# A change to a kernel

A Trainium2 kernel in raw Bass. Each change is traced through the code before it is run; then its result is given, and at the end why.

## The inputs

From the reference program:

~~~python
D_MODEL = 1024
BATCH = 1
SEQ = 1024
DEPTH = 2
HEAD_DIM = 64
BLOCK = 128
EPS = 1e-6
RET_HEADS = 4
RET_QK_DIM = 64
RET_V_DIM = 128
RET_CHUNK = 128
RET_THETA = 10000.0
DIL_HEADS = 8
DIL_PATTERNS = ((128, 1), (512, 4), (2048, 16))
SWA_Q_HEADS = 16
SWA_KV_HEADS = 4
SWA_WINDOW = 128
ROPE_THETA = 500000.0
ROPE_DIMS = HEAD_DIM // 4
D_FF = 4 * D_MODEL
EVEN_SPLITS = (RET_HEADS * RET_QK_DIM, RET_HEADS * RET_QK_DIM, RET_HEADS * RET_V_DIM, RET_HEADS * RET_V_DIM,
               DIL_HEADS * HEAD_DIM, DIL_HEADS * HEAD_DIM, DIL_HEADS * HEAD_DIM)
EVEN_IN = sum(EVEN_SPLITS)
EVEN_MIX = RET_HEADS * RET_V_DIM + DIL_HEADS * HEAD_DIM
SWA_SPLITS = (SWA_Q_HEADS * HEAD_DIM, SWA_KV_HEADS * HEAD_DIM, SWA_KV_HEADS * HEAD_DIM)
SWA_IN = sum(SWA_SPLITS)
SWA_MIX = SWA_Q_HEADS * HEAD_DIM
kernel_name = 'hybrid_retention_dilated_swa_block'
_drawn_inputs = setup_inputs
def setup_inputs(seed: int = 0) -> dict:
    key = jax.random.key(seed)
    ks = jax.random.split(key, 20)
    ne, no = (DEPTH + 1) // 2, DEPTH // 2
    f32 = jnp.float32
    def w(k, shape, fan_in):
        return jax.random.normal(k, shape, f32) * (fan_in ** -0.5)
    def gain(k, shape):
        return 1.0 + 0.05 * jax.random.normal(k, shape, f32)
    return {
        'x': jax.random.normal(ks[0], (BATCH, SEQ, D_MODEL), f32),
        'positions': jnp.broadcast_to(jnp.arange(SEQ, dtype=jnp.int32), (BATCH, SEQ)),
        'norm_mix': gain(ks[1], (DEPTH, D_MODEL)),
        'norm_mlp': gain(ks[2], (DEPTH, D_MODEL)),
        'mlp_w_up': w(ks[3], (DEPTH, D_MODEL, D_FF), D_MODEL),
        'mlp_w_down': w(ks[4], (DEPTH, D_FF, D_MODEL), D_FF),
        'hyb_w_in': w(ks[5], (ne, D_MODEL, EVEN_IN), D_MODEL),
        'hyb_w_out': w(ks[6], (ne, EVEN_MIX, D_MODEL), EVEN_MIX),
        'ret_gn_gain': gain(ks[7], (ne, RET_HEADS, RET_V_DIM)),
        'dil_q_gain': gain(ks[8], (ne, HEAD_DIM)),
        'dil_k_gain': gain(ks[9], (ne, HEAD_DIM)),
        'swa_w_qkv': w(ks[10], (no, D_MODEL, SWA_IN), D_MODEL),
        'swa_b_qkv': 0.02 * jax.random.normal(ks[11], (no, SWA_IN), f32),
        'swa_w_out': w(ks[12], (no, SWA_MIX, D_MODEL), SWA_MIX),
        'swa_q_gain': gain(ks[13], (no, HEAD_DIM)),
        'swa_k_gain': gain(ks[14], (no, HEAD_DIM)),
        'swa_sinks': 0.5 * jax.random.normal(ks[15], (no, SWA_Q_HEADS), f32),
    }
def setup_inputs(seed=0):
    import zlib
    import numpy as np
    out = dict(_drawn_inputs(seed))
    spreads = {}
    factors = {'dil_q_gain': 8.0,
     'dil_k_gain': 8.0,
     'swa_b_qkv': 4.686,
     'swa_q_gain': 8.0,
     'swa_k_gain': 8.0,
     'swa_sinks': 200.0}
    for name, (base, spread) in spreads.items():
        noise = np.random.default_rng([zlib.crc32(name.encode()), seed]).standard_normal(out[name].shape)
        drawn = base * np.exp(spread * noise) if base else spread * noise
        out[name] = __import__('jax').numpy.asarray(drawn.astype(out[name].dtype))
    for name, factor in factors.items():
        out[name] = (out[name] * factor).astype(out[name].dtype)
    return out
~~~

## The kernel

This version passes the check below. Parts that the changes do not touch are left out, as marked.

~~~python
import math
import concourse.bass as bass
from concourse import mybir
from contextlib import ExitStack
class Steps:
    def __init__(self, eng, sem):
        self.eng, self.sem, self.base, self.n = eng, sem, 0, 0
    def did(self, ins):
        ins.then_inc(self.sem, 1)
        self.n += 1
    def wait(self):
        self.eng.wait_ge(self.sem, self.base + self.n)
# ... lines 13 to 18 left out
def hybrid_trunk(nc, x_in, positions, norm_mix, norm_mlp, w_up, w_down, w_in, w_out0, gn_gain, dq_gain, dk_gain,
# ... lines 20 to 24 left out
    P = 128
    S, D = x_in.shape[1], x_in.shape[2]
    T = S // P
    KD = D // P
    FF = w_up.shape[2]
    EPS = 1e-6
    HD = 64
    W = 384
    RH, RV = 4, 128
    HALF_R, HALF_D = HD // 2, HD // 8
    NG = 4
    OUTW = (384, 384, 256)
    FC = 256
    NC = FF // FC
    BIG = 1e30
    QSCALE = -(HD ** -0.5)
    GEMM_BANKS, U_BANKS, D_BANKS = 2, 4, 4
    LG = [math.log1p(-(2.0 ** (-5.0 - h))) for h in range(RH)]
    N_DR, N_O0 = 0, NG * 2 * T
# ... lines 44 to 46 left out
    P_M0 = P_O0 + 12
    P_S = P_M0 + 4 * NC
    P_O1 = P_S + NG * 4
    P_M1 = P_O1 + 12
    KQ, KR = 3, 4
# ... lines 52 to 54 left out
    F_S = F_M0 + 2 * NC * 16
# ... lines 56 to 59 left out
    with ctx:
        def sb(name, shape, dt=f32):
            return ctx.enter_context(nc.sbuf_tensor(name, shape, dt))
        def ps(name, shape):
            return ctx.enter_context(nc.psum_tensor(name, shape, f32))
        def sem(name):
            return ctx.enter_context(nc.semaphore(name))
        hT_hi = sb("hT_hi", [P, KD, S], f32r)
        hT_lo = sb("hT_lo", [P, KD, S], f32r)
        W_hi = sb("W_hi", [P, 2, KD * W], f32r)
        W_lo = sb("W_lo", [P, 2, KD * W], f32r)
        raw = sb("raw", [P, 2, 1024])
        X = sb("X", [P, T, D])
        nlm = sb("nlm", [P, T * P])
        biasS = nlm[:, 0:2 * W].rearrange("p (g n) -> p g n", g=2)
        cosR = sb("cosR", [P, T, HALF_R])
        sinR = sb("sinR", [P, T, HALF_R])
        cosD = sb("cosD", [P, T, HALF_D])
        sinD = sb("sinD", [P, T, HALF_D])
        ident = sb("ident", [P, P])
        gainD = sb("gainD", [P, 4, HD])
        c1 = sb("c1", [P, 1024])
        decay = c1[:, 0:RH * P].rearrange("p (h q) -> p h q", h=RH)
        gnB = c1[:, RH * P:2 * RH * P]
        swm = c1[:, 0:2 * P]
        gainS = c1[:, 2 * P:2 * P + 5 * HD].rearrange("p (h d) -> p h d", h=5)
        sq = sb("sq", [P, 5 * HD])
        ropeA = sb("ropeA", [P, 5 * 16])
        ropeB = sb("ropeB", [P, 5 * 16])
        rA, rB = sq[:, 0:2 * HD], sq[:, 2 * HD:4 * HD]
        st = sb("st", [P, 128])
        neghalf = st[:, 0:8]
        ss = st[:, 8:16]
        rstd = st[:, 16:24]
# ... lines 94 to 102 left out
        bst = st[:, 92:98]
        bag = st[:, 98:102]
        A0 = (nc.sbuf_base + 31) // 32 * 32
        off = [A0]
        def at(name, shape, dt=f32):
            t = nc.alloc_sbuf_tensor_at(name, shape, dt, offset=off[0])
            off[0] += 4 * int(math.prod(shape[1:]))
            assert off[0] <= nc.sbuf_usable_end, (name, off[0])
            return t
        RING = 4
        G = at("G", [P, RING, W])
        V = at("V", [P, T, 2 * HD])
        QK = at("QK", [P, 2, W])
        kT = at("kT", [P, S])
        qT = at("qT", [P, 2, 2 * P])
        Pm = at("Pm", [P, 2, 1024])
        pT = at("pT", [P, 2, 1024])
# ... lines 120 to 122 left out
        re = at("re", [P, 2, RV])
        rQK = at("rQK", [P, 2, 2 * HD])
        rqT = at("rqT", [HD, 3, P])
        off[0] = A0
        a_hi, a_lo = [0, 0], [0, 0]
        a_hi[0], a_lo[0] = at("a_hi0", [P, 2, S], f32r), at("a_lo0", [P, 2, S], f32r)
        r2 = at("r2", [P, 2, 512])
        act1 = off[0]
        a_hi[1], a_lo[1] = at("a_hi1", [P, 2, S], f32r), at("a_lo1", [P, 2, S], f32r)
        trig = off[0]
        off[0] = act1
        xnA, gA, junkA = at("xnA", [P, 2, D]), at("gA", [P, D]), at("junkA", [P, D])
        off[0] = A0
        xnB, gB, junkB = at("xnB", [P, 2, D]), at("gB", [P, D]), at("junkB", [P, D])
        nbuf = [(xnA, gA, junkA), (xnA, gA, junkA), (xnB, gB, junkB), (xnA, gA, junkA)]
        off[0] = A0
        di, di4 = at("di", [P, T * P], i32), at("di4", [P, T * P], i32)
        df, t1, t2 = at("df", [P, T * P]), at("t1", [P, T * P]), at("t2", [P, T * P])
        assert off[0] <= act1
        off[0] = trig
        NA = HALF_R + HALF_D
        posi, posf = at("posi", [P, T], i32), at("posf", [P, T])
        invt, ang, nn = at("invt", [P, NA]), at("ang", [P, T, NA]), at("nn", [P, T, NA])
        tri, dq = at("tri", [P, P]), at("dq", [P, P + 3])
# ... lines 147 to 153 left out
        d_out = [tp[:, 0:512], tp[:, 512:1024], o_ps[:, :], qt[:, :]]
# ... lines 155 to 159 left out
        w_ready = sem("w_ready")
# ... lines 161 to 164 left out
        g_full = sem("g_full")
        spilled, stored = sem("spilled"), sem("stored")
# ... lines 167 to 171 left out
        gemm_done, gemm_evac = sem("gemm_done"), sem("gemm_evac")
# ... lines 173 to 179 left out
        u_done, u_evac, a_sq, a_hi_done, a_ready, d_done, d_evac = [
            sem(n) for n in ("u_done", "u_evac", "a_sq", "a_hi_done", "a_ready", "d_done", "d_evac")]
# ... lines 182 to 185 left out
            eng.wait_ge(phase, 4 * k)
        def unit(n):
            return n // (2 * T), n % (2 * T) // 2, n % 2
# ... lines 189 to 195 stand in the diff
            def free(first, p):
                if not (isinstance(first, int) and first + p < 2):
                    sp.wait_ge(w_ready, first + p - 1)
            def rows(w, p, n):
                return w.rearrange("(d q) n -> q d n", q=P)[:, n * p:n * (p + 1), :]
            def runs(w, parts, first):
                for p in range(4):
                    free(first, p)
                    dst = raw[:, p % 2, 0:2 * W].rearrange("q (d n) -> q d n", d=2)
                    for c, n, start in parts:
                        sp.dma_start(dst[:, :, c:c + n], rows(w, p, 2)[:, :, bass.ds(start, n)]).then_inc(raw_full[p % 2], 16)
# ... lines 207 to 225 left out
            def load_up(l, c, first):
                for p in range(2):
                    free(first, p)
                    sp.dma_start(raw[:, p, :].rearrange("q (d n) -> q d n", d=4),
                                 rows(w_up[l], p, 4)[:, :, bass.ds(c * FC, FC)]).then_inc(raw_full[p], 16)
            def load_down(l, c, first):
                src = w_down[l].rearrange("(c q) n -> q c n", q=P)
                for p in range(2):
                    free(first, p)
                    sp.dma_start(raw[:, p, :].rearrange("q (o n) -> q o n", o=1),
# ... lines 236 to 243 stand in the diff
                load_down(l, NC - 1, first + PD_LAST)
            def bcast(v, n):
                return v.rearrange("(o n) -> o n", o=1).to_broadcast([P, n])
            xt = x_in[0].rearrange("(t q) d -> q t d", q=P)
            sp.dma_start(X[:, 0, :], xt[:, 0, :]).then_inc(x_full[0], 16)
            sp.dma_start(gA[:, :], bcast(norm_mix[0], D)).then_inc(g_full, 16)
            for i in range(1, T):
                sp.dma_start(X[:, i, :], xt[:, i, :]).then_inc(x_full[i], 16)
# ... lines 252 to 260 left out
            for g in (2, 3):
                sp.wait_ge(gemm_evac, N_S + (g - 1) * T + GEMM_BANKS)
                b, dst = b_qkv[0], biasS[:, g % 2, :]
                sp.dma_start(dst[:, 0:4 * HD], bcast(b[g * 4 * HD:(g + 1) * 4 * HD], 4 * HD)).then_inc(bias_in, 16)
                for n in range(2):
                    first = D + (n * 4 + g) * HD
                    sp.dma_start(dst[:, (4 + n) * HD:(5 + n) * HD], bcast(b[first:first + HD], HD)).then_inc(bias_in, 16)
                load_S(g, P_S + 4 * g)
            load_out(w_out1[0], P_O1)
# ... lines 270 to 276 stand in the diff
        def _(pe):
            mm = nc.tensor.matmul
            def three(o, a, b, first, last):
                mm(o, a[0], b[0], start=first, stop=False)
                mm(o, a[0], b[1], start=False, stop=False)
                return mm(o, a[1], b[0], start=False, stop=last)
            def tile_T(src, i, k, side):
                b = nt_out[side][i % 2]
                if i >= 2:
                    pe.wait_ge(ht_ready, k + i - 1)
                for d in range(KD):
                    last = nc.tensor.transpose(b[:, d * P:(d + 1) * P], src[:, d * P:(d + 1) * P], ident[:, :])
                last.then_inc(nt_done, 1)
            def norm_T(m, i, k, side):
                pe.wait_ge(xn_ready, m * T + i + 1)
                tile_T(nbuf[m][0][:, i % 2, :], i, k, side)
            def gemm_steps(n, slot, i, width, piece, k):
                o = gp[:, i % 2, 0:width]
                pe.wait_ge(gemm_evac, n + 1)
                pe.wait_ge(ht_ready, k + i + 1)
                for d in range(KD):
                    if i == 0 and d % 2 == 0:
                        pe.wait_ge(w_ready, piece + d // 2 + 1)
                    c = slice(i * P, (i + 1) * P)
                    w = slice(d * width, (d + 1) * width)
                    last = three(o, (hT_hi[:, d, c], hT_lo[:, d, c]), (W_hi[:, slot, w], W_lo[:, slot, w]),
                                 d == 0, d == KD - 1)
                    if d == KD - 1:
                        last.then_inc(gemm_done, 1)
# ... lines 306 to 309 left out
            def scores(kind, n, u0):
# ... lines 311 to 315 left out
                if kind == "D":
                    r = slice(HD * j, HD * (j + 1))
                    for c in range(0, (a + 1) * P, 512):
                        e = min(c + 512, (a + 1) * P)
                        last = mm(sc[:, c:e], qT[r, a % 2, 0:P], kT[r, c:e], start=True, stop=True)
                else:
                    k0 = max(a - 1, 0) * P
                    for e in range(2):
                        r = slice(HD * e, HD * (e + 1))
                        last = mm(sc[:, e * 512:e * 512 + (a + 1) * P - k0], qT[r, a % 2, j * P:(j + 1) * P],
                                  kT[r, k0:(a + 1) * P], start=True, stop=True)
                last.then_inc(s_done, 1)
# ... lines 328 to 332 left out
            def trans(kind, n, u0):
# ... lines 334 to 337 left out
                for c, to, _, _ in blocks(kind, a):
                    last = nc.tensor.transpose(tp[:, to:to + P], Pm[:, j, c:c + P], ident[:, :])
                last.then_inc(tp_done, 1)
            def values(kind, n, u0):
# ... lines 342 to 348 left out
                for m, (_, to, c, e) in enumerate(bl):
                    last = mm(o_ps[:, e * HD:(e + 1) * HD], pT[:, j, to:to + P], V[:, c, v0:v0 + HD],
                              start=(m == 0 or bl[m - 1][3] != e), stop=(m == len(bl) - 1 or bl[m + 1][3] != e))
                last.then_inc(pv_done, 1)
            def heads_T(kind, t, a0):
                pe.wait_ge(qk_ready, a0 + t + 1)
                for m in range(2 if kind == "D" else 3):
                    last = nc.tensor.transpose(qt[:, m * P:(m + 1) * P], QK[:, t % 2, m * P:(m + 1) * P], ident[:, :])
                last.then_inc(qt_done, 1)
            def ret_T(r, n):
# ... lines 359 to 361 left out
                for m, src in enumerate((q, k, qx)):
                    last = nc.tensor.transpose(qt[0:HD, m * P:(m + 1) * P], src, ident[:, :])
                last.then_inc(r_qt, 1)
# ... lines 365 to 371 left out
            def ret_values(r, n):
# ... lines 373 to 376 left out
                last = mm(o, rsT[:, :], G[:, r % RING, 2 * HD:2 * HD + RV], start=True, stop=(r == 0))
                if r >= 1:
                    pe.wait_ge(r_R, n)
                    last = mm(o, rqT[:, 2, :], rR[:, r % 2, :], start=False, stop=True)
                last.then_inc(r_o, 1)
# ... lines 382 to 417 left out
            def up(m, c, su, piece, k, middle=None):
                pe.wait_ge(w_ready, piece + 2)
                for sh in range(2):
                    pe.wait_ge(ht_ready, k + T // 2 * (sh + 1))
                    for ft in range(2):
                        o = u_out[2 * sh + ft]
                        pe.wait_ge(u_evac, m * 4 * NC + 4 * c + 2 * sh + ft + 1)
                        for d in range(KD):
                            w = slice(d * FC + ft * P, d * FC + (ft + 1) * P)
                            r = slice(sh * 512, (sh + 1) * 512)
# ... lines 428 to 462 stand in the diff
            pe.wait_ge(pool_step, SETUP_ID)
            for i in range(T):
                norm_T(0, i, 0, 0)
            with pe.Fori(0, NG) as g:
                mix_slots("D", N_DR + g * 2 * T, g * 2 * T, g * T, (0, 1), (P_DR + 8 * g, P_DR + 8 * g + 4), 0, g, 2 * T + 2)
            barrier(pe, PH_DR)
            out_proj(N_O0, (0, 1, 0), P_O0, T, 1)
# ... lines 470 to 478 stand in the diff
                mix_slots("S", N_S + q * 2 * T, U_S + q * 4 * T, A_S + q * 2 * T, (1, 0), (P_S + 8 * q, P_S + 8 * q + 4),
                          3 * T, 0, 2 * T + 3)
            barrier(pe, PH_S)
            out_proj(N_O1, (1, 0, 1), P_O1, 4 * T, 3)
            mlp(1, P_M1, 0, 5 * T, N_O1 + 3 * T, lambda: last_norms(3, 5 * T), None)
        @block.scalar
        def _(act):
            A = nc.scalar.activation
            step = Steps(act, act_step)
            def split_hi(p, slot, width, full, rows=2):
                act.wait_ge(raw_full[p % 2], full)
                n = rows * width
                A(W_hi[:, slot, n * p:n * (p + 1)], raw[:, p % 2, 0:n], ACT.Copy).then_inc(w_hi, 1)
            def square(m, i):
                n = m * T + i
                if n >= 1:
                    act.wait_ge(ss_ready, n)
                A(nbuf[m][2][:, :], X[:, i, :], ACT.Square, accum_out=ss[:, i:i + 1]).then_inc(ss_ready, 1)
            def copy_T(i, k, side):
                act.wait_ge(nt_done, k + i + 1)
                A(hT_hi[:, :, i * P:(i + 1) * P], nt_out[side][i % 2].rearrange("p (d c) -> p d c", d=KD),
                  ACT.Copy).then_inc(ht_hi, 1)
            def mix_slots(kind, n0, u0, a0, slots, full, g, last_slot):
                units = 2 * T if kind == "D" else 4 * T
                for t in range(last_slot):
                    r = t - T - 1
                    for j in range(2):
                        if j == 0 and 1 <= t <= 2 * T and kind == "D":
# ... lines 507 to 509 left out
                            A(G[:, (t - 1) % RING, :], gp[:, (t - 1) % 2, 0:W], ACT.Copy).then_inc(gemm_evac, 1)
                            if 0 <= r:
                                act.wait_ge(gemm_evac, n0 + t + GEMM_BANKS)
                                A(re[:, r % 2, :], G[:, (t - 1) % RING, 2 * HD + RV:W], ACT.Exp, scale=-1.0).then_inc(r_exp, 1)
                        if j == 0 and 0 <= t - 1 < units // 2:
                            H = 4 if kind == "D" else 5
                            act.wait_ge(gemm_evac, n0 + t + GEMM_BANKS)
# ... lines 517 to 523 left out
                        if 0 <= n - 1 < units:
                            _, a, _ = unit(n - 1)
# ... lines 526 to 530 left out
                        if 0 <= n < units:
                            _, a, _ = unit(n)
# ... lines 533 to 538 left out
                            else:
                                z0 = 2 * (n % 4)
                                A(es[:, z0:z0 + 2], es[:, z0:z0 + 2], ACT.Exp)
                                for e in range(2):
                                    z = slice(z0 + e, z0 + e + 1)
                                    last = A(Pm[:, j, e * 256:e * 256 + w], Pm[:, j, e * 256:e * 256 + w], ACT.Exp,
                                             scale=-1.0, bias=negm[:, z], accum_out=den[:, z])
                                last.then_inc(p_ready, 1)
# ... lines 547 to 559 left out
            def gain_load(dst, v):
                act.dma_start(dst[:, :], v.rearrange("(o n) -> o n", o=1).to_broadcast([P, D])).then_inc(g_full, 16)
            def out_proj(n0, slots, F, k, m, xsrc, FM):
                for i in range(T):
                    copy_T(i, k, 0)
                    act.dma_start(X[:, i, :], xsrc[:, i, :]).then_inc(x_full[i], 16)
# ... lines 566 to 568 left out
                for p in range(4):
                    split_hi(p, slots[2], OUTW[2], F + 32 * (KQ + 1) + 16 * (p // 2 + 1))
                act.wait_ge(gemm_done, n0 + 2 * T)
                for p in range(2):
                    split_hi(p, slots[1], FC, FM + 16, 4)
                for i in range(T + 2):
                    if i < T:
                        act.wait_ge(gemm_evac, n0 + 2 * T + i + 1 + GEMM_BANKS)
# ... lines 577 to 588 stand in the diff
                        n = m * 4 * NC + 4 * c + 2 * sh + ft
                        act.wait_ge(u_done, n + 1)
                        if not (isinstance(n, int) and n < 2):
                            act.wait_ge(a_ready, n - 1)
# ... lines 593 to 613 stand in the diff
                          allow_slow_non_contiguous=True).then_inc(pos_in, 16)
            for n in range(2):
                act.dma_start(gainD[:, n, :], bc(dq_gain[0], HD)).then_inc(const_in, 16)
# ... lines 617 to 620 left out
            for h in range(RH):
# ... lines 622 to 624 left out
                last = A(cdec[:, h:h + 1], dq[:, P + 2:P + 3], ACT.Exp, scale=LG[h])
# ... lines 626 to 645 left out
            for n in range(4):
                act.dma_start(gainS[:, n, :], bc(sq_gain[0], HD)).then_inc(c1_in, 16)
            act.dma_start(gainS[:, 4, :], bc(sk_gain[0], HD)).then_inc(c1_in, 16)
            for g in range(2):
                act.dma_start(biasS[:, g, 0:4 * HD], bc(b_qkv[0, g * 4 * HD:(g + 1) * 4 * HD], 4 * HD)).then_inc(bias_in, 16)
                for n in range(2):
                    first = D + (n * 4 + g) * HD
                    act.dma_start(biasS[:, g, (4 + n) * HD:(5 + n) * HD], bc(b_qkv[0, first:first + HD], HD)).then_inc(bias_in, 16)
            xt = x_in[0].rearrange("(t q) d -> q t d", q=P)
            spill = x_spill.rearrange("(t q) d -> q t d", q=P)
# ... lines 656 to 670 stand in the diff
                           lambda p: F_S + (q + 1) * 64 * KQ + 16 * KQ * (p // 2 + 1)), 0, 2 * T + 3)
            barrier(act, PH_S)
            gain_load(gA, norm_mlp[1])
            out_proj(N_O1, (1, 0, 1), F_O1, 4 * T, 3, spill, F_M1)
            mlp(1, 0, F_M1, N_O1 + 3 * T)
        @block.vector
        def _(dve):
# ... lines 678 to 702 left out
            def angles():
# ... lines 704 to 732 left out
                E.tensor_scalar(gainD[:, 0:2, :], gainD[:, 0:2, :], QSCALE, None, ALU.mult).then_inc(gains_ready, 1)
# ... lines 734 to 739 left out
            def lo_T(i, k, side):
                dve.wait_ge(ht_hi, k + i + 1)
                c = slice(i * P, (i + 1) * P)
                E.tensor_tensor(hT_lo[:, :, c], nt_out[side][i % 2].rearrange("p (d c) -> p d c", d=KD),
                                hT_hi[:, :, c].bitcast(f32), ALU.subtract).then_inc(ht_ready, 1)
            def normed(m, i, k):
                xn, gain, _ = nbuf[m]
                if i == 0:
                    dve.wait_ge(g_full, 16 * (m + 1))
                dve.wait_ge(rstd_ready, m * T + i + 1)
                if i >= 2:
                    dve.wait_ge(nt_done, k + i - 1)
                E.scalar_tensor_tensor(xn[:, i % 2, :], X[:, i, :], rstd[:, i:i + 1], gain[:, :], ALU.mult,
                                       ALU.mult).then_inc(xn_ready, 1)
            def ret_rope(h, r, n, evac):
                dve.wait_ge(gemm_evac, evac)
                if r >= 2:
                    dve.wait_ge(r_x, n - 1)
                g = G[:, r % RING, :]
# ... lines 759 to 772 left out
                E.tensor_scalar(QK[:, r % 2, 5 * HD:6 * HD], q[:, HD:2 * HD], zeta[:, bass.ds(h, 1)], None,
                                ALU.mult).then_inc(r_qk, 1)
# ... lines 775 to 782 left out
            def ret_state(h, r, n):
                dve.wait_ge(r_st, n + 1)
                E.tensor_tensor(rsT[:, :], sc[:, 0:P], decay[:, bass.ds(h, 1), :].rearrange("p o q -> p (o q)"),
                                ALU.mult).then_inc(r_sT, 1)
# ... lines 787 to 789 left out
                else:
                    dve.wait_ge(r_R, n)
                    E.scalar_tensor_tensor(new, rR[:, r % 2, :], cdec[0:HD, bass.ds(h, 1)], r_add,
                                           ALU.mult, ALU.add).then_inc(r_R, 1)
            def ret_out(h, r, n):
# ... lines 795 to 802 left out
                E.tensor_tensor(X[:, r, bass.ds(h * RV, RV)], rA, rsg[:, r % 2, :], ALU.mult).then_inc(r_x, 1)
            def sums(kind, t, a0):
# ... lines 805 to 807 left out
                E.tensor_reduce(ss[:, 0:H], sq[:, 0:H * HD].rearrange("p (h d) -> p h d", h=H), AX.X, ALU.add).then_inc(h_ss, 1)
            def prep(kind, t, a0):
# ... lines 810 to 825 left out
                if kind == "D":
                    E.tensor_tensor(q4, A3, B3, ALU.add).then_inc(qk_ready, 1)
# ... lines 828 to 831 left out
            def maxima(kind, n, u0, g):
# ... lines 833 to 838 left out
                if kind == "D":
                    z = n % 4
                    E.tensor_tensor_reduce(out=Pm[:, j, 0:w], in0=sc[:, 0:w], in1=nlm[:, (T - 1 - a) * P:T * P], scale=1.0,
                                           scalar=3e38, op0=ALU.add, op1=ALU.min, accum_out=negm[:, z:z + 1]).then_inc(sm_ready, 1)
# ... lines 843 to 853 left out
            def outputs(kind, n, u0, g):
                gg, a, j = unit(n)
                if kind == "D":
# ... lines 857 to 860 left out
                    E.tensor_scalar(X[:, a, bass.ds(g * 2 * HD + D // 2 + j * HD, HD)], o_ps[:, 0:HD],
                                    rden[:, z:z + 1], None, ALU.mult).then_inc(o_evac, 1)
# ... lines 863 to 869 left out
                E.tensor_tensor(X[:, a, bass.ds((g + gg) * 4 * HD + 2 * j * HD, 2 * HD)].rearrange("p (e d) -> p e d", e=2),
                                o_ps[:, 0:2 * HD].rearrange("p (e d) -> p e d", e=2),
                                rden[:, z].rearrange("p (e o) -> p e o", o=1).to_broadcast([P, 2, HD]), ALU.mult).then_inc(o_evac, 1)
            def mix_slots(kind, n0, u0, a0, g, last_slot):
                units = 2 * T if kind == "D" else 4 * T
                for t in range(last_slot):
                    r = t - T - 1
                    for j in range(2):
                        n = 2 * t + j - 4
                        if kind == "S" and j == 0 and 1 <= t <= 2 * T:
# ... lines 880 to 884 left out
                            E.tensor_tensor(G[:, (t - 1) % RING, :], gp[:, (t - 1) % 2, 0:W], biasS[:, (t - 1) // T, :],
                                            ALU.add).then_inc(gemm_evac, 1)
# ... lines 887 to 901 left out
            def out_proj(n0, k, m, full):
# ... lines 903 to 905 left out
                for j, w in enumerate(OUTW):
                    for i in range(T + (2 if j == 2 else 0)):
                        if i < T:
                            if j == 0:
                                dve.wait_ge(x_full[i], full)
                            dve.wait_ge(gemm_done, n0 + j * T + i + 1)
                            E.tensor_tensor(X[:, i, c:c + w], gp[:, i % 2, 0:w], X[:, i, c:c + w], ALU.add).then_inc(gemm_evac, 1)
# ... lines 913 to 916 left out
                        if j == 2 and i >= 2:
                            lo_T(i - 2, k + T, 0)
                    c += w
            def square(m, c):
                for sh in range(2):
                    for ft in range(2):
# ... lines 923 to 943 stand in the diff
                    normed(0, i, 0)
                if i >= 1:
                    lo_T(i - 1, 0, 0)
            angles()
            with dve.Fori(0, NG) as g:
                step.enter(g, T * 4 + 2 * T + T * 11)
                mix_slots("D", N_DR + g * 2 * T, g * 2 * T, g * T, g, 2 * T + 2)
                step.leave(NG)
# ... lines 952 to 964 stand in the diff
            step.did(E.tensor_scalar(nsink, nsink, -1.0, None, ALU.mult))
            step.wait()
            dve.wait_ge(pool_step, SETUP_POOL + NG * 2 * T + 3)
            dve.wait_ge(spilled, 16 * T)
            with dve.Fori(0, NG // 2) as q:
                step.enter(q, 2 * T * 5 + 4 * T * 5)
                mix_slots("S", N_S + q * 2 * T, U_S + q * 4 * T, A_S + q * 2 * T, 2 * q, 2 * T + 4)
                step.leave(NG // 2)
# ... lines 973 to 980 stand in the diff
            step = Steps(pool, pool_step)
            def split_lo(piece, p, slot, n):
                pool.wait_ge(w_hi, piece + p + 1)
                c = slice(p * n, (p + 1) * n)
                E.tensor_tensor(W_lo[:, slot, c], raw[:, p % 2, 0:n], W_hi[:, slot, c].bitcast(f32),
                                ALU.subtract).then_inc(w_ready, 1)
            def norm_rstd(m, i):
                pool.wait_ge(ss_ready, m * T + i + 1)
                step.did(E.tensor_scalar(rstd[:, i:i + 1], ss[:, i:i + 1], 1.0 / D, EPS, ALU.mult, ALU.add))
                step.wait()
                E.tensor_tensor(rstd[:, i:i + 1], rstd[:, i:i + 1], neghalf[:, 0:1], ALU.pow).then_inc(rstd_ready, 1)
            def mix_slots(kind, n0, u0, a0, slots, pieces, g, last_slot):
                H = 4 if kind == "D" else 5
                units = 2 * T if kind == "D" else 4 * T
                gain = gainD[:, :, :] if kind == "D" else gainS
                for t in range(last_slot):
                    r = t - T - 1
                    if 0 <= t - 1 < units // 2:
                        pool.wait_ge(gemm_evac, n0 + t + GEMM_BANKS)
                        if t - 1 >= 2:
                            pool.wait_ge(qt_done, a0 + t - 2)
                        E.tensor_tensor(QK[:, (t - 1) % 2, 0:H * HD].rearrange("p (h d) -> p h d", h=H),
                                        G[:, (t - 1) % RING, 0:H * HD].rearrange("p (h d) -> p h d", h=H),
                                        gain, ALU.mult).then_inc(h_gain, 1)
# ... lines 1005 to 1009 left out
                    if 0 <= t - 1 < units // 2:
# ... lines 1011 to 1014 left out
                        E.tensor_tensor(rstd[:, 0:H], rstd[:, 0:H], neghalf[:, 0:H], ALU.pow).then_inc(h_rstd, 1)
# ... lines 1016 to 1030 left out
            def split_two(piece, slot):
                for p in range(2):
                    split_lo(piece, p, slot, 1024)
            def hidden(m, c, par):
                for sh in range(2):
                    for ft in range(2):
                        n = m * 4 * NC + 4 * c + 2 * sh + ft
                        pool.wait_ge(a_hi_done, n + 1)
# ... lines 1039 to 1056 stand in the diff
            step.did(E.iota(dq[:, 0:P], pattern=[[1, P]], base=0, channel_multiplier=-1, allow_small_or_imprecise_dtypes=True))
            step.did(E.memset(tri[:, :], HD ** -0.5))
            step.did(E.iota(dq[:, P:P + 1], pattern=[[0, 1]], base=1, channel_multiplier=1, allow_small_or_imprecise_dtypes=True))
# ... lines 1060 to 1085 left out
            step.did(E.memset(swm, 0.0))
            step.wait()
            step.did(E.affine_select(out=swm, in_=swm, compare_op=ALU.is_ge, fill=BIG, base=P, pattern=[[-1, 2 * P]],
                                     channel_multiplier=1))
            step.wait()
            step.did(E.affine_select(out=swm, in_=swm, compare_op=ALU.is_ge, fill=BIG, base=-1, pattern=[[1, 2 * P]],
# ... lines 1092 to 1101 stand in the diff
                step.enter(q, 2 * T)
                mix_slots("S", N_S + q * 2 * T, U_S + q * 4 * T, A_S + q * 2 * T, (1, 0), (P_S + 8 * q + 4, P_S + 8 * q + 8), 0, 2 * T + 3)
                step.leave(NG // 2)
            barrier(pool, PH_S)
            out_proj(P_O1, (1, 0, 1), 3, P_M1)
            mlp(1, P_M1, 0)
# ... lines 1108 to 1114 left out
def kernel(**inputs):
# ... lines 1116 to 1125 left out
    shape = tuple(inputs['x'].shape)
# ... lines 1127 to 1131 left out
~~~

## The check

Each version is built for the chip and then run in the instruction-level simulator with its race detector on. The run must end, and the outputs must be finite and agree with the reference within bounds. A version can fail by a data race, a semaphore race, a deadlock, NaN or inf, wrong values, a read of memory that it has not written, or a refusal by the build. The simulator fills memory that was never written with NaN and refuses most reads of bytes that still belong to an earlier tile.

## Change 1, to the kernel above

~~~diff
--- before.py
+++ after.py
@@ -189,7 +189,10 @@
         def width(kind, a):
             return (a + 1) * P if kind == "D" else min(a + 1, 2) * P
         SPLIT_AT = {2: 0, 3: 1, 4: 2, 5: 3}
-        PU0, PD0, PU1, PD_LAST = 0, 2, 4, 4 * NC - 2
+        PU0, PU1, PD0, PD_LAST = 0, 2, 4, 4 * NC - 2
+        LAST = [(0, 0), (0, 1), (1, 0), (1, 1)] + [(c, i) for i in range(2, T) for c in range(2)]
+        def last_sums(m, i, c=1):
+            return m * 16 * NC + 16 * (NC - 2) + 2 * LAST.index((c, i)) + 2
         block = ctx.enter_context(nc.Block())
         @block.sync
         def _(sp):
@@ -236,8 +239,8 @@
                                  src[:, bass.ds(c * 2 + p, 1), :]).then_inc(raw_full[p], 16)
             def load_mlp(l, first):
                 load_up(l, 0, first + PU0)
+                load_up(l, 1, first + PU1)
                 load_down(l, 0, first + PD0)
-                load_up(l, 1, first + PU1)
                 with sp.Fori(0, NC - 2) as c:
                     load_up(l, c + 2, first + 6 + 4 * c)
                     load_down(l, c + 1, first + 8 + 4 * c)
@@ -270,7 +273,7 @@
             load_mlp(1, P_M1)
             ot = out[0].rearrange("(t q) d -> q t d", q=P)
             for i in range(T):
-                sp.wait_ge(d_evac, D_BANKS + 2 * 16 * NC - 16 + 2 * i + 2)
+                sp.wait_ge(d_evac, D_BANKS + last_sums(1, i))
                 sp.dma_start(ot[:, i, :], X[:, i, :]).then_inc(stored, 16)
             sp.wait_ge(stored, 16 * T)
         @block.tensor
@@ -428,35 +431,45 @@
                             last = three(o, (W_hi[:, su, w], W_lo[:, su, w]), (hT_hi[:, d, r], hT_lo[:, d, r]),
                                          d == 0, d == KD - 1)
                         last.then_inc(u_done, 1)
-                    if sh == 0 and middle:
-                        middle()
-            def down(m, c, par, sd, piece, after=None):
+                        if middle and (sh, ft) == (0, 0):
+                            middle()
+            def down_tile(n, s, i, par, slot):
+                for nh in range(2):
+                    pe.wait_ge(d_evac, n + 2 * s + nh + 1)
+                    for ft in range(2):
+                        r = slice(i * P, (i + 1) * P)
+                        w = slice(ft * D + nh * 512, ft * D + (nh + 1) * 512)
+                        last = three(d_out[(2 * s + nh) % D_BANKS], (a_hi[par][:, ft, r], a_lo[par][:, ft, r]),
+                                     (W_hi[:, slot, w], W_lo[:, slot, w]), ft == 0, ft == 1)
+                    last.then_inc(d_done, 1)
+            def down(m, c, par, slot, piece):
                 pe.wait_ge(w_ready, piece + 2)
                 pe.wait_ge(a_ready, m * 4 * NC + 4 * c + 4)
                 for i in range(T):
-                    for nh in range(2):
-                        o = d_out[(2 * i + nh) % D_BANKS]
-                        pe.wait_ge(d_evac, m * 16 * NC + 16 * c + 2 * i + nh + 1)
-                        for ft in range(2):
-                            r = slice(i * P, (i + 1) * P)
-                            w = slice(ft * D + nh * 512, ft * D + (nh + 1) * 512)
-                            last = three(o, (a_hi[par][:, ft, r], a_lo[par][:, ft, r]),
-                                         (W_hi[:, sd, w], W_lo[:, sd, w]), ft == 0, ft == 1)
-                        last.then_inc(d_done, 1)
+                    down_tile(m * 16 * NC + 16 * c, i, i, par, slot)
+            def mlp(m, first, s0, k, n_out, middle, after):
+                s1 = 1 - s0
+                pe.wait_ge(gemm_evac, n_out + GEMM_BANKS)
+                up(m, 0, s0, first + PU0, k, middle)
+                up(m, 1, s1, first + PU1, k)
+                down(m, 0, 0, s0, first + PD0)
+                up(m, 2, s1, first + 6, k)
+                with pe.Fori(0, NC // 2 - 2) as q:
+                    down(m, 2 * q + 1, 1, s0, first + 8 * q + 8)
+                    up(m, 2 * q + 3, s1, first + 8 * q + 10, k)
+                    down(m, 2 * q + 2, 0, s0, first + 8 * q + 12)
+                    up(m, 2 * q + 4, s1, first + 8 * q + 14, k)
+                down(m, NC - 3, 1, s0, first + 4 * NC - 8)
+                up(m, NC - 1, s1, first + 4 * NC - 6, k)
+                pe.wait_ge(w_ready, first + 4 * NC - 2)
+                pe.wait_ge(a_ready, (m + 1) * 4 * NC - 4)
+                for s, (c, i) in enumerate(LAST):
+                    if s == 2:
+                        pe.wait_ge(w_ready, first + 4 * NC)
+                        pe.wait_ge(a_ready, (m + 1) * 4 * NC)
+                    down_tile(m * 16 * NC + 16 * (NC - 2), s, i, c, (s0, s1)[c])
                     if after:
-                        after(i)
-            def mlp(m, first, su, k, n_out, middle, after):
-                sd = 1 - su
-                pe.wait_ge(gemm_evac, n_out + GEMM_BANKS)
-                up(m, 0, su, first + PU0, k, middle)
-                up(m, 1, su, first + PU1, k)
-                down(m, 0, 0, sd, first + PD0)
-                with pe.Fori(0, NC // 2 - 1) as q:
-                    up(m, 2 * q + 2, su, first + 8 * q + 6, k)
-                    down(m, 2 * q + 1, 1, sd, first + 8 * q + 8)
-                    up(m, 2 * q + 3, su, first + 8 * q + 10, k)
-                    down(m, 2 * q + 2, 0, sd, first + 8 * q + 12)
-                down(m, NC - 1, 1, sd, first + PD_LAST, after)
+                        after(c, i)
             pe.sem_inc(gemm_evac, GEMM_BANKS)
             pe.sem_inc(u_evac, U_BANKS)
             pe.sem_inc(d_evac, D_BANKS)
@@ -470,9 +483,12 @@
             def last_norms(m, k):
                 norm_T(m, T - 2, k, 0)
                 norm_T(m, T - 1, k, 0)
-            mlp(0, P_M0, 1, 2 * T, N_O0 + 3 * T, lambda: last_norms(1, 2 * T),
-                lambda i: norm_T(2, i - 2, 3 * T, 1) if i >= 2 else None)
-            norm_T(2, T - 2, 3 * T, 1)
+            def next_norm(c, i):
+                if (c, i) == (0, 2):
+                    norm_T(2, 0, 3 * T, 1)
+                if c == 1 and i >= 2:
+                    norm_T(2, i - 1, 3 * T, 1)
+            mlp(0, P_M0, 1, 2 * T, N_O0 + 3 * T, lambda: last_norms(1, 2 * T), next_norm)
             norm_T(2, T - 1, 3 * T, 1)
             pe.wait_ge(ht_ready, 4 * T)
             with pe.Fori(0, NG // 2) as q:
@@ -577,12 +593,12 @@
                         square(m, i)
                     if i >= 2:
                         copy_T(i - 2, k + T, 0)
-            def split_up(su, full):
+            def split_up(slot, full):
                 for p in range(2):
-                    split_hi(p, su, FC, full, 4)
-            def split_down(sd, full):
+                    split_hi(p, slot, FC, full, 4)
+            def split_down(slot, full):
                 for p in range(2):
-                    split_hi(p, sd, D, full, 1)
+                    split_hi(p, slot, D, full, 1)
             def hidden(m, c, par):
                 for sh in range(2):
                     for ft in range(2):
@@ -593,21 +609,20 @@
                         A(r2[:, ft, :], u_out[2 * sh + ft], ACT.Relu).then_inc(u_evac, 1)
                         act.wait_ge(a_sq, n + 1)
                         A(a_hi[par][:, ft, sh * 512:(sh + 1) * 512], r2[:, ft, :], ACT.Copy).then_inc(a_hi_done, 1)
-            def mlp(m, su, FM, n_out):
-                sd = 1 - su
+            def mlp(m, s0, FM, n_out):
+                s1 = 1 - s0
                 act.wait_ge(gemm_done, n_out)
-                split_down(sd, FM + 32)
+                split_up(s1, FM + 32)
                 hidden(m, 0, 0)
-                split_up(su, FM + 48)
+                split_down(s0, FM + 48)
                 hidden(m, 1, 1)
                 with act.Fori(0, NC // 2 - 1) as q:
                     for u in range(2):
-                        split_up(su, FM + 16 * (4 + 4 * q + 2 * u))
+                        split_up(s1, FM + 16 * (4 + 4 * q + 2 * u))
                         act.wait_ge(d_done, m * 16 * NC + (2 * q + u + 1) * 16)
-                        split_down(sd, FM + 16 * (5 + 4 * q + 2 * u))
+                        split_down(s0, FM + 16 * (5 + 4 * q + 2 * u))
                         hidden(m, 2 * q + u + 2, u)
-                act.wait_ge(d_done, m * 16 * NC + (NC - 1) * 16)
-                split_down(sd, FM + 16 * 2 * NC)
+                split_down(s1, FM + 16 * 2 * NC)
             def bc(v, n):
                 return v.rearrange("(o n) -> o n", o=1).to_broadcast([P, n])
             act.dma_start(posi[:, :], positions[0].rearrange("(t q) -> q t", q=P),
@@ -656,15 +671,22 @@
             out_proj(N_O0, (0, 1, 0), F_O0, T, 1, xt, F_M0)
             mlp(0, 1, F_M0, N_O0 + 3 * T)
             gain_load(gB, norm_mix[1])
-            for p in range(4):
-                split_hi(p, 1, W, F_S + 16 * KQ * (p // 2 + 1))
-            for i in range(T + 2):
-                if i < T:
-                    act.wait_ge(d_evac, D_BANKS + 16 * (NC - 1) + 2 * i + 2)
-                    act.dma_start(spill[:, i, :], X[:, i, :]).then_inc(spilled, 16)
-                    square(2, i)
+            for i in range(T):
+                if i == T - 1:
+                    act.wait_ge(d_done, last_sums(0, i, 0))
+                    for p in range(2):
+                        split_hi(p, 1, W, F_S + 16 * KQ)
+                act.wait_ge(d_evac, D_BANKS + last_sums(0, i))
+                act.dma_start(spill[:, i, :], X[:, i, :]).then_inc(spilled, 16)
+                square(2, i)
+                if i == 2:
+                    copy_T(0, 3 * T, 1)
+                if i == T - 1:
+                    for p in (2, 3):
+                        split_hi(p, 1, W, F_S + 32 * KQ)
                 if i >= 2:
-                    copy_T(i - 2, 3 * T, 1)
+                    copy_T(i - 1, 3 * T, 1)
+            copy_T(T - 1, 3 * T, 1)
             with act.Fori(0, NG // 2) as q:
                 mix_slots("S", N_S + q * 2 * T, U_S + q * 4 * T, A_S + q * 2 * T, (1, 0),
                           (lambda p: F_S + q * 64 * KQ + 32 * KQ + 16 * KQ * (p // 2 + 1),
@@ -923,21 +945,18 @@
                         n = m * 4 * NC + 4 * c + 2 * sh + ft
                         dve.wait_ge(u_evac, n + 1 + U_BANKS)
                         E.tensor_tensor(r2[:, ft, :], r2[:, ft, :], r2[:, ft, :], ALU.mult).then_inc(a_sq, 1)
-            def add_down(m, c, i):
+            def add_down(n, s, i):
                 for nh in range(2):
-                    n = m * 16 * NC + 16 * c + 2 * i + nh
-                    dve.wait_ge(d_done, n + 1)
+                    dve.wait_ge(d_done, n + 2 * s + nh + 1)
                     x = X[:, i, nh * 512:(nh + 1) * 512]
-                    E.tensor_tensor(x, d_out[(2 * i + nh) % D_BANKS], x, ALU.add).then_inc(d_evac, 1)
+                    E.tensor_tensor(x, d_out[(2 * s + nh) % D_BANKS], x, ALU.add).then_inc(d_evac, 1)
             def mlp(m):
                 square(m, 0)
                 square(m, 1)
                 with dve.Fori(0, NC - 2) as c:
                     for i in range(T):
-                        add_down(m, c, i)
+                        add_down(m * 16 * NC + 16 * c, i, i)
                     square(m, c + 2)
-                for i in range(T):
-                    add_down(m, NC - 2, i)
             masks()
             for i in range(T + 1):
                 if i < T:
@@ -952,13 +971,17 @@
             barrier(dve, PH_DR)
             out_proj(N_O0, T, 1, 32)
             mlp(0)
-            for i in range(T + 2):
-                if i < T:
-                    add_down(0, NC - 1, i)
-                if 1 <= i <= T:
+            for s, (c, i) in enumerate(LAST):
+                add_down(16 * (NC - 2), s, i)
+                if (c, i) == (1, 1):
+                    normed(2, 0, 3 * T)
+                if c == 0 and i >= 2:
                     normed(2, i - 1, 3 * T)
-                if i >= 2:
+                if c == 1 and i >= 2:
                     lo_T(i - 2, 3 * T, 1)
+            normed(2, T - 1, 3 * T)
+            lo_T(T - 2, 3 * T, 1)
+            lo_T(T - 1, 3 * T, 1)
             dve.wait_ge(c1_in, 16 * 5)
             E.tensor_scalar(gainS[:, 0:4, :], gainS[:, 0:4, :], QSCALE, None, ALU.mult).then_inc(gains_ready, 1)
             dve.wait_ge(sink_in, 16)
@@ -973,8 +996,8 @@
             barrier(dve, PH_S)
             out_proj(N_O1, 4 * T, 3, 48)
             mlp(1)
-            for i in range(T):
-                add_down(1, NC - 1, i)
+            for s, (_, i) in enumerate(LAST):
+                add_down(16 * NC + 16 * (NC - 2), s, i)
         @block.gpsimd
         def _(pool):
             E = nc.gpsimd
@@ -1039,18 +1062,18 @@
                         r = slice(sh * 512, (sh + 1) * 512)
                         E.tensor_tensor(a_lo[par][:, ft, r], r2[:, ft, :], a_hi[par][:, ft, r].bitcast(f32),
                                         ALU.subtract).then_inc(a_ready, 1)
-            def mlp(m, first, su):
-                sd = 1 - su
-                split_two(first + PD0, sd)
+            def mlp(m, first, s0):
+                s1 = 1 - s0
+                split_two(first + PU1, s1)
                 hidden(m, 0, 0)
-                split_two(first + PU1, su)
+                split_two(first + PD0, s0)
                 hidden(m, 1, 1)
                 with pool.Fori(0, NC // 2 - 1) as q:
                     for u in range(2):
-                        split_two(first + 6 + 8 * q + 4 * u, su)
-                        split_two(first + 8 + 8 * q + 4 * u, sd)
+                        split_two(first + 6 + 8 * q + 4 * u, s1)
+                        split_two(first + 8 + 8 * q + 4 * u, s0)
                         hidden(m, 2 * q + u + 2, u)
-                split_two(first + PD_LAST, sd)
+                split_two(first + PD_LAST, s1)
             step.did(E.iota(di[:, :], pattern=[[-1, T * P]], base=(T - 1) * P, channel_multiplier=1))
             step.did(E.memset(ident[:, :], 0.0))
             step.did(E.memset(neghalf, -0.5))
@@ -1092,10 +1115,13 @@
                                      channel_multiplier=-1))
             out_proj(P_O0, (0, 1, 0), 1, P_M0)
             mlp(0, P_M0, 1)
-            for p in range(4):
+            for i in range(T):
+                if i == T - 1:
+                    for p in range(2):
+                        split_lo(P_S, p, 1, 2 * W)
+                norm_rstd(2, i)
+            for p in (2, 3):
                 split_lo(P_S, p, 1, 2 * W)
-            for i in range(T):
-                norm_rstd(2, i)
             pool.wait_ge(c1_in, 16 * 5)
             pool.wait_ge(gains_ready, 2)
             with pool.Fori(0, NG // 2) as q:
~~~

### Trace

**Step 1. Hunks in order.**
- Constants: PU1 becomes 2, PD0 becomes 4. LAST and `last_sums` are new; they index `d_done` and `d_evac`.
- SP: `load_up(l, 1)` moves before `load_down(l, 0)` through `raw`. The output store waits on `last_sums(1, i)`.
- PE: `middle` runs after (sh, ft) = (0, 0). `down_tile` is new. The loop order changes. The last two chunks interleave over `a_hi/a_lo[0]` with slot s0 and `a_hi/a_lo[1]` with slot s1. `next_norm` replaces the norm callbacks.
- ACT: split slots change, the late `d_done` wait goes, and the tail with spill, `square(2, i)` and `copy_T` is rebuilt.
- DVE: `add_down(n, s, i)`, a shorter `mlp`, and a rebuilt tail with `normed(2, ...)` and `lo_T`.
- Pool: slots change, and `split_lo` for P_S sits around the last `norm_rstd`.

**Step 2. Piece numbers.** T = 8, NC = 16. SP order is up0 at 0, up1 at 2, down0 at 4, up(c+2) at 6+4c, down(c+1) at 8+4c, and last down15 at 62. PE: q = 0 gives down1 at 8, up3 at 10, down2 at 12, up4 at 14. q = 3 gives down7 at 32 = 8+4·6. q = 5 ends with up14 at 54 = 6+4·12. Then down13 is at 56 and up15 at 58. down14 needs `first + 62`, since its pieces are 60 and 61; down15 needs `first + 64`. ACT splits and Pool's `split_two` follow the same order, and the final `FM + 16 * 2 * NC` is 32 loads per `raw` half. The counts agree.

**Step 3. Are the weight slots overwritten early?** up0 is in s0, which `out_proj` filled through `slots[1]` (1, then 0 for layer 1). up1 goes to s1 after `act.wait_ge(gemm_done, n_out)`. `split_down(s0)` follows `hidden(m, 0, 0)`, whose four `u_done` waits mean that up0 has finished reading. In the loop `split_up(s1)` follows the previous hidden, and `split_down(s0)` follows `act.wait_ge(d_done, m * 16 * NC + (2 * q + u + 1) * 16)`. The last `split_down(s1)` follows hidden 15, so up15 is done. The slots hold.

**Step 4. Can the new order deadlock?** PE runs up0, up1, down0, up2, down1, up3. up1 needs pieces 2 and 3, split before hidden 0. down0 needs pieces 4 and 5, split after hidden 0, which needs up0 only. up2 needs pieces 6 and 7, after hidden 1, which needs up1. Hidden 2 follows d_done 16, which down0 gives. DVE does add_down 0, then square 2, the order in which PE makes them. At the end PE does down13, up15, tiles (0,0) and (0,1), then waits for pieces 62 and 63; those need hidden 15 alone. No cycle appears there.

**Step 5. `middle` moved.** It now follows `u_out[0]` and precedes `u_out[1]`. The transposes wait on `xn_ready` and `ht_ready` from the out_proj phase, and ACT reaches their copies before `mlp`. The sh = 1 half still waits `ht_ready` k+8. The bank map of `nt_out` and `u_out` is left out, but `u_out[1]` was also written before these transposes in the old order, with its evacuation later on ACT, so an overlap would have broken that order.

**Step 6. Sum counters.** LAST has 16 entries: (0,0), (0,1), (1,0), (1,1), (0,2), (1,2), ... (0,7), (1,7). `last_sums(0, 0)` = 224+4+2 = 230, `last_sums(0, 2)` = 224+10+2 = 236, `last_sums(0, 7)` = 256. DVE's loop leaves `d_done` consumption at 14·16 = 224, and add_down uses the same s, so bank `(2 * s + nh) % D_BANKS` matches on both sides. X tile i is final only after (1, i), and this is what spill and store wait for.

**Step 7. Activation buffers in the tail: who still reads `a_hi[0]` and `a_lo[0]`?** `down_tile(..., s, i, c, (s0, s1)[c])` passes par = c. Chunk 14 was written by hidden with u = 0, so its data are in `a_hi[0]` and `a_lo[0]`. These are read at s = 0, 1, 4, 6, 8, 10, 12, 14. Earlier, chunk 14 was complete before the last chunk, which used par 1 only.

**Step 8. What shares those bytes?** After `off[0] = A0` come `a_hi0` [P, 2, 1024] at A0+0 to 8191 and `a_lo0` at 8192 to 16383; `r2` ends at 20480 = act1. After a second `off[0] = A0` come `xnB` [P, 2, D] at 0 to 8191, `gB` at 8192 to 12287 and `junkB` at 12288 to 16383. So `xnB` is `a_hi[0]`, `gB` is the ft = 0 half of `a_lo[0]`, and `junkB` is the ft = 1 half. `nbuf[2]` is the B set.

**Step 9. Is `gain_load(gB, norm_mix[1])` ordered after the last read of `a_lo[0]`?** ACT issues it straight after `mlp(0, 1, F_M0, ...)`. The last `d_done` wait in that function is at q = 6, u = 1: 14·16 = 224, which is down13. The removed line `act.wait_ge(d_done, m * 16 * NC + (NC - 1) * 16)` was the one that covered down14. What remains is `split_down(s0)`, hidden 15 and `split_down(s1)`, which wait `u_done`, `a_sq`, `a_ready` and `raw_full`, none of them incremented by a chunk 14 down tile. PE's waits before (0, 0), (0, 1) and (0, 2) are `d_evac`, `w_ready` and `a_ready`, none raised by the gB DMA. Nothing orders this DMA write after PE's stationary reads `a_lo[par][:, 0, r]` for chunk 14.

**Step 10. Further writers.** `square(2, 0)` writes `junkB` after `d_evac` 4+230, when only (1,0) is summed; (0,2) to (0,7) still read `a_lo[0][:, 1, ...]`. DVE's `normed(2, 0, 3 * T)` at (1,1) writes `xnB[:, 0, :]`, which is `a_hi[0][:, 0, :]`, and the tiles from (0,2) on read its columns 256 to 1023. The only waits there are `g_full` and `rstd_ready`. In value terms the residual sums would be damaged as well.

**Step 11. The rest of the tail.** `split_hi(p, 1, W, ...)` into slot 1 = s0 waits `d_done` at `last_sums(0, 7, 0)` = 254, after (0,7), so the weights were protected while the activations were not. `next_norm` issues norm 0 at (0,2) and norm 1 at (1,2); DVE makes norm 0 at (1,1) and norm 1 at (0,2), ahead of each use. No stall shows.

**Step 12. Weighing.** The slots, pieces and counters agree. The fault is that chunk 14's par 0 activations stay live to s = 14, while `gB`, `junkB` and `xnB` are written over them without order. The unordered pair of step 9 exists on every schedule, and the detector should meet it in layer 0, before any output can be compared. The forecast is a data race in SBUF, with wrong values as its consequence.

Verdict before the run: it fails with a data race (chance of passing: 3 in 100).

### Result

The version failed with a data race.

~~~text
RaceCondition: Single-core race (core 0)
WRITE(gB_71) without proper synchronization with prior op READ(a_lo0_63) which is PE instruction #6149, but this WRITE is only synchronized with PE instructions through #6140. The current op is SDMA packets on HWDGE queue of Activation (qActDynamicHW) engines 0,1,2,3,4,5,6,7,8,9,10,11,12,13,14,15 (#27 on engine 0).
Prior Instruction I-3581 :  PE Matmult out=[dt.float32@tp_set+512:[[1024, 128], [1, 512]]] in=[dt.float32r@W_hi_set+3584:[[6144, 128], [1, 512]], dt.float32r@a_lo0_63_set:[[2048, 128], [1, 128]]] start_tensor_calc=False stop_tensor_calc=False tile_size=(128, 128) tile_position=(0, 0) 
Current Instruction I-7968 : ACT DMACopy out=[dt.float32@gB_71_set:[[1024, 128], [1, 1024]]] in=[dt.float32@in_norm_mix_set+1024:[[0, 128], [1, 1024]]] queue=qActDynamicHW mode=Copy oob_is_err=True cce_op=AluOpType.bypass single_packet=False ant_dge_precooked=True  update:S[g_full]+=16
~~~

## Trying a fix

Steps 8 and 9 of the trace found it: `gB_71` lies on the ft = 0 half of `a_lo0_63`, still read by the chunk 14 tiles. PE #6149 is a read beyond the #6140 that the write is ordered after. Step 10's `junkB` and `xnB` need other bytes as well.

~~~diff
--- before.py
+++ after.py
@@ -133,6 +133,10 @@
         off[0] = act1
         xnA, gA, junkA = at("xnA", [P, 2, D]), at("gA", [P, D]), at("junkA", [P, D])
-        off[0] = A0
-        xnB, gB, junkB = at("xnB", [P, 2, D]), at("gB", [P, D]), at("junkB", [P, D])
+        off[0] = act1 - 4 * D
+        xnB = at("xnB", [P, 1, D])
+        off[0] = trig
+        gB = at("gB", [P, D])
+        junkB = W_lo[:, 1, 2 * D:3 * D]
+        XN_BUFS = (2, 2, 1, 2)
         nbuf = [(xnA, gA, junkA), (xnA, gA, junkA), (xnB, gB, junkB), (xnA, gA, junkA)]
         off[0] = A0
@@ -293,5 +297,5 @@
             def norm_T(m, i, k, side):
                 pe.wait_ge(xn_ready, m * T + i + 1)
-                tile_T(nbuf[m][0][:, i % 2, :], i, k, side)
+                tile_T(nbuf[m][0][:, i % XN_BUFS[m], :], i, k, side)
             def gemm_steps(n, slot, i, width, piece, k):
                 o = gp[:, i % 2, 0:width]
@@ -770,7 +774,7 @@
                     dve.wait_ge(g_full, 16 * (m + 1))
                 dve.wait_ge(rstd_ready, m * T + i + 1)
-                if i >= 2:
-                    dve.wait_ge(nt_done, k + i - 1)
-                E.scalar_tensor_tensor(xn[:, i % 2, :], X[:, i, :], rstd[:, i:i + 1], gain[:, :], ALU.mult,
+                if i >= XN_BUFS[m]:
+                    dve.wait_ge(nt_done, k + i + 1 - XN_BUFS[m])
+                E.scalar_tensor_tensor(xn[:, i % XN_BUFS[m], :], X[:, i, :], rstd[:, i:i + 1], gain[:, :], ALU.mult,
                                        ALU.mult).then_inc(xn_ready, 1)
             def ret_rope(h, r, n, evac):
~~~

`xnB` takes the bytes of `r2`, dead once `a_ready` covers chunk 15; `gB` starts at `trig`; `junkB` takes columns 2048 to 3071 of `W_lo` slot 1, unused by down weights. One `xnB` row makes each norm wait for the previous transposes, which PE issues without needing it, so no cycle shows. Risks are the 4096 bytes above `trig`, likely available since the left-out retention buffers lie there, and the float32r square output. A pass is likelier than not. Chance of passing: 80 in 100.

The patched version failed with a data race.

~~~text
RaceCondition: Single-core race (core 0)
READ(X) without proper synchronization with prior op WRITE(X) which is DVE instruction #1351, but this READ is only synchronized with DVE instructions through #1350.
Prior Instruction I-10005 : DVE TensorTensor wait:S[d_done]>=233 out=[dt.float32@X_set+2048:[[8192, 128], [1, 512]]] in=[dt.float32@tp_set:[[1024, 128], [1, 512]], dt.float32@X_set+2048:[[8192, 128], [1, 512]]] op=AluOpType.add  update:S[d_evac]++1
Current Instruction I-10012 : DVE TensorTensor wait:S[d_done]>=235 out=[dt.float32@X_set+2048:[[8192, 128], [1, 512]]] in=[dt.float32@o_ps_set:[[512, 128], [1, 512]], dt.float32@X_set+2048:[[8192, 128], [1, 512]]] op=AluOpType.add  update:S[d_evac]++1
~~~

### A second try, on top of the first

The first fault is gone and another that it hid now shows. The thresholds 233 and 235 are 224 + 9 and 224 + 11, so DVE adds tile (0, 2) at s = 4 and then (1, 2) at s = 5, both into the first half of `X[:, 2, :]`. PE's wait before the sum numbered 235 asks `d_evac` only for the sum four earlier, 231, so write #1351 is covered by nothing; instructions through #1350 are. Before the change, two sums into one tile lay sixteen apart. `LAST` puts them two apart for every i from 2 on, in both layers. The repair has to make DVE see its earlier sums complete. A wait in `add_down` serves both tails; a wait on PE would hold back matmuls that need no such order.

~~~diff
--- before.py
+++ after.py
@@ -951,4 +951,6 @@
                         E.tensor_tensor(r2[:, ft, :], r2[:, ft, :], r2[:, ft, :], ALU.mult).then_inc(a_sq, 1)
             def add_down(n, s, i):
+                if isinstance(n, int):
+                    dve.wait_ge(d_evac, D_BANKS + n + 2 * s)
                 for nh in range(2):
                     dve.wait_ge(d_done, n + 2 * s + nh + 1)
~~~

Before tile s exactly n + 2 * s sums have been issued, and `d_evac` starts with `D_BANKS` from PE, so the new wait asks for DVE's own finished sums and nothing later. It cannot stall. At (1, 2) it asks for 4 + 234, which includes write #1351. Loop calls pass an expression and stay as they were, with sixteen sums between repeats. What remains is a further fault later in the tail or in the sliding-window phase, which no run has reached. Chance of passing: 80 in 100.

The patched version passed the check.

The run confirms that no race remains in the simulator and that 4096 bytes fit above `trig`, which the first try guessed from left-out buffers; on a chip the version was not run. The patch cures both faults and keeps the interleaving. It gives up the second `xnB` row, and the new wait also stands before `(0, i)` tiles, which need none. Neither `junkB`'s move nor `XN_BUFS` was tested alone.

## Why change 1 failed

A buffer that another engine reads may be rewritten only when its writer has waited, directly or through other engines, for the last read of those bytes. The code decides it: aliased offsets and no wait. In the passing kernel `act.wait_ge(d_done, m * 16 * NC + (NC - 1) * 16)` covered chunk 14, and chunk 15 read only par 1. A chip could be harmed: the Trainium skill's overview calls unsynchronized concurrent access to the same memory a real hazard, and the later `a_lo[0]` tiles could read gain values (not run).

The second rule: on one engine other than TensorE, program order alone does not make a read after a write safe. Before the change, sixteen sums' distance let PE's bank waits on `d_evac`, passed back through `d_done`, supply that order. The Trainium skill's VectorE page measured stale reads between consecutive instructions, and says that one intervening instruction removes them. The other half's sum and `normed(2, 1, 3 * T)` stand between these two in layer 0, so harm there is unlikely (not run).

The trace in hindsight. The forecast was right, by the real cause. Steps 8 and 9 decided it.

Step 10 is false in "when only (1,0) is summed": `d_evac` 4+230 means (0,0), (0,1) and (1,0) are all summed. Its further overwrites by `junkB` and `xnB` are absent from the patched version; no message names them.

Step 5 did not need the left-out bank map: it argued from the old order, in which an overlap of `u_out[1]` with these transposes would already have lost data.

Steps 6 and 10 never tested the two adds to one X tile at neighbouring values of s. Step 6 checked the banks and the counters but not how far apart the sums into one tile had come. The first try's run showed that race, and the patched version passed with a wait for it.

To carry over. When a reordering keeps a double-buffered operand live longer, list every tensor placed at the same offset and check that each of its writers still waits for the operand's new last read, above all where a completion wait was removed. Where it brings two updates of one tile closer together, check that a wait still orders the second after the first, on the same engine too.
